# A change to a kernel

A Trainium2 kernel in raw Bass. Each change is traced through the code before it is run; then its result is given, and at the end why.

## The inputs

From the reference program:

~~~python
D_MODEL = 1024
BATCH = 1
SEQ = 256
DEPTH = 2
GRID_W = 64
CTX_LEN = 256
N_MIXERS = 2
N_HEADS = 16
HEAD_DIM = D_MODEL // N_HEADS
NA_KH = 8
NA_KW = 16
NA_QCB = NA_KW
NA_KCB = 2 * NA_KW
WA_KV_HEADS = 4
WA_GROUPS = N_HEADS // WA_KV_HEADS
WA_WINDOW = 128
WA_BLOCK = 128
D_FF = 2816
FFN_RES = 0.5
ROPE_BASE = 10000.0
N_MOD = 9
ALPHA = (2 * DEPTH) ** 0.25
BETA = (8 * DEPTH) ** -0.25
LN_EPS = 1e-5
NEG_INF = -1e30
N_NA_LAYERS = (DEPTH + 1) // 2
N_WA_LAYERS = DEPTH // 2
SGU_HEADS = 4
SGU_HEAD_DIM = 64
SGU_W = SGU_HEADS * SGU_HEAD_DIM
CHUNK = 128
FNET_GROUPS = 4
FNET_GROUP_DIM = 64
FNET_W = FNET_GROUPS * FNET_GROUP_DIM
MLA_HEADS = 4
QK_NOPE_DIM = 128
QK_ROPE_DIM = 64
QK_DIM = QK_NOPE_DIM + QK_ROPE_DIM
V_DIM = 128
Q_LORA = 256
KV_LORA = 128
MLA_W = MLA_HEADS * V_DIM
Q_BLOCK = 128
ROPE_THETA = 10000.0
OFF_U = 0
OFF_V = OFF_U + SGU_W
OFF_F = OFF_V + SGU_W
OFF_Q = OFF_F + FNET_W
OFF_KV = OFF_Q + Q_LORA
OFF_KR = OFF_KV + KV_LORA
N_EXPERTS = 16
EPS = 1e-6
def setup_inputs(seed=0):
    out = dict(first_inputs(seed))
    for name, value in second_inputs(seed + 1).items():
        if name != "x":
            out[name + "_2"] = value
    return out
def setup_inputs(seed=0):
    import zlib
    import numpy as np
    out = dict(_drawn_inputs(seed))
    spreads = {}
    factors = {'ctx': 3.528,
     'b_mod': 7.356,
     'na_rpb': 8.0,
     'wa_sinks': 8.0,
     'ctx_2': 3.392,
     'b_ada_2': 4.233,
     'sgu_norm_2': 8.0,
     'b_sgu_2': 8.0,
     'q_lora_norm_2': 8.0,
     'kv_lora_norm_2': 8.0,
     'q_norm_2': 8.0,
     'k_norm_2': 8.0}
    for name, (base, spread) in spreads.items():
        noise = np.random.default_rng([zlib.crc32(name.encode()), seed]).standard_normal(out[name].shape)
        drawn = base * np.exp(spread * noise) if base else spread * noise
        out[name] = __import__('jax').numpy.asarray(drawn.astype(out[name].dtype))
    for name, factor in factors.items():
        out[name] = (out[name] * factor).astype(out[name].dtype)
    return out
~~~

## The kernel

This version passes the check below. Parts that the changes do not touch are left out, as marked.

~~~python
from collections import deque
from contextlib import ExitStack, contextmanager
import numpy as np
import concourse.bass as bass
from concourse import mybir
F32 = mybir.dt.float32
F32R = mybir.dt.float32r
ALU = mybir.AluOpType
ACT = mybir.ActivationFunctionType
AXX = mybir.AxisListType.X
ds = bass.ds
P = 128
D = 1024
KD = D // P
S = 256
C = 256
# ... lines 17 to 22 stand in the diff
HALVES = ((0, 12), (12, 10))
GRID_W = 64
ROWS = S // GRID_W
HEADS = 16
HD = 64
# ... lines 28 to 33 left out
RING = 4
AHEAD = 3
# ... lines 36 to 38 left out
RIDERS = (
# ... lines 40 to 42 left out
     (("w_mod", 1, 1, 2, 2, 2), ("w_ada_2", 1, 2, 1, 1, 1)), (("w_mod", 1, 4, 1, 2, 4),)),
# ... lines 44 to 50 stand in the diff
RING_SLOTS = ((5, 6, 0, 1, 2, 3, 4), (7, 5, 6, 0, 1, 2, 3, 4))
EXPERT_UNIT = 4096
N_EXP = 16
# ... lines 54 to 129 left out
        self.sems, self.n, self.var, self.last = sems, dict(start), {}, None
# ... lines 131 to 134 left out
    def next(self, key, k=1):
        self.n[key] = self.n.get(key, 0) + k
        return self.sem(key), self.value(key)
    def peek(self, key, more=0):
        return self.sem(key), self.value(key, more)
    def filled(self, b):
        return self.sems[f"bank_ready{b}"], self.value(f"bank_read{b}")
    def mark(self, key, k=1):
        self.last = self.next(key, k)
        return self.last[0], k
# ... lines 145 to 150 left out
        before = dict(self.n)
# ... lines 152 to 163 left out
        self.last = None
SEMS = (
# ... lines 166 to 171 left out
    + [f"mod_used{q}" for q in range(4)]
# ... lines 173 to 179 stand in the diff
       "slots_ready", "gate_used", "up_used", "silu_ready", "hid_ready", "hid_turned", "kv_ready", "rope_half", "mixed", "gate_root"]
# ... lines 181 to 189 left out
    for half, (_, nf) in enumerate(HALVES):
        for kind, first, last, ridden in (("up", 1 - half, nf // 2, riders[2 * half]), ("down", 0, KD // 2, riders[2 * half + 1])):
# ... lines 192 to 198 left out
def build(nc, a, out):
    lay, _ = table_layout()
# ... lines 201 to 212 left out
    whi = new("whi", [P, RING, UNIT], F32R)
    wlo = new("wlo", [P, RING, UNIT], F32R)
    xin_at = top[0]
    xhi = new("xhi", [P, KD, T], F32R)
    xlo = new("xlo", [P, KD, T], F32R)
# ... lines 218 to 222 left out
    mod = new("mod", [P, 3, 72, 2])
    conds = new("conds", [P, 2, KD, 32])
    tmp = new("tmp", [P, 4, T])
    mb = new("mb", [P, KD, 2])
    small = new("small", [P, 64])
    eps_ln, eps_rms, eps_eps = small[:, 61:62], small[:, 62:63], small[:, 63:64]
    sinks, nsinks = small[:, 8:24], small[:, 24:40]
    KB = 1024
    hsum = tmp[:, 3, :]
    vrow = at("vrow", [P, 4, P], F32, big)
    xtok = at("xtok", [P, 4, D], F32, big + 2 * KB)
    hhi = at("hhi", [P, 12, T], F32R, big)
    hlo = at("hlo", [P, 12, T], F32R, big + 24 * KB)
    hm = at("hm", [P, KD, T], F32, big + 48 * KB)
# ... lines 237 to 239 left out
    aohi = at("aohi", [P, KD, T], F32R, big)
    aolo = at("aolo", [P, KD, T], F32R, big + 16 * KB)
# ... lines 242 to 254 left out
    gate_row = tables[:, lay["dft_n"][0]:lay["dft_n"][0] + D]
# ... lines 256 to 302 left out
    def tab(name, *cols):
        at0, w = lay[name]
        return tables[:, at0:at0 + w] if not cols else tables[:, at0 + cols[0]:at0 + cols[1]]
    def v(name, i=0, n=None):
        tile, row, cnt = VEC[name]
        return vec[:, tile, row + i:row + i + (cnt - i if n is None else n)]
    MOD_IN = (0, 1, 0, 2)
    def mcol(m, j, k, g):
        return mod[:, MOD_IN[m], j * KD + k, g:g + 1]
    SHIFT1, SCALE1, GATE1, SHIFT2, SCALE2, GATE2, SHIFT3, SCALE3, GATE3 = range(9)
    with ExitStack() as ctx:
        s = {name: ctx.enter_context(nc.semaphore(name)) for name in SEMS}
        bank = [ctx.enter_context(nc.psum_tensor(f"bank{b}", [P, T], F32)) for b in range(8)]
# ... lines 316 to 334 left out
        WA_COMING = {0: ("q", 2, 0, KD), 1: ("q", 3, 0, KD), 2: ("k", 1, 0, KD // 2), 3: ("k", 1, KD // 2, KD), 4: ("q", 4, 0, KD),
# ... lines 336 to 382 left out
            def unit(src, width):
                slot = unit_no[0] % RING
                unit_no[0] += 1
                sp.wait_ge(*n.next("split_ready"))
                kt, cols = src.shape[1], src.shape[2]
                dst = raw[:, slot, 0:kt * cols].rearrange("p (k c) -> p k c", k=kt)
                sp.dma_start(dst, src).then_inc(s[f"raw_full{slot}"], 16)
# ... lines 390 to 518 left out
        def _(pe):
            n = Counts(s, {"split_ready:use": RING, "macs_done": MACS_AHEAD})
            use_no = [0]
            pe.sem_inc(s["units_done"], RING)
# ... lines 523 to 525 left out
            def acquire(b):
                pe.wait_ge(*n.next(f"bank_read{b}:free"))
# ... lines 528 to 531 left out
            def unit():
                slot = use_no[0] % RING
                use_no[0] += 1
                pe.wait_ge(*n.next("split_ready:use"))
                return slot
# ... lines 537 to 549 left out
            def first_mods():
                for i in range(FIRST_BLOCKS):
# ... lines 552 to 559 left out
                    evacuated(i)
# ... lines 561 to 567 stand in the diff
                    wh, wl = (w[:, slot, k * P:(k + 1) * P] for w in (whi, wlo))
                    o = bank[b][:, cols]
# ... lines 570 to 576 stand in the diff
                for k in (2 * q, 2 * q + 1):
# ... lines 578 to 594 left out
            def first_products(banks, all_cols, before):
# ... lines 596 to 599 left out
                for k in range(KD):
                    pe.wait_ge(s["x_ready"], before + k + 1)
                    for b, slot in zip(banks, slots):
# ... lines 603 to 605 left out
                        pe.matmul(o, wh, xhi[:, k, cols], start=(k == 0), stop=False)
                        pe.matmul(o, wh, xlo[:, k, cols], start=False, stop=False)
# ... lines 608 to 619 stand in the diff
                    on_dve = m and rider[3] > 0
                    if kind == "down" and start == 0:
                        made = n.n.get("hidden_ready", 0)
                        n.next("hidden_ready", nf)
                        pe.wait_ge(s["hidden_ready"], made + nf // 2)
                    used = [0, 1, 2, 3] if kind == "up" else [0, 1]
                    loop = {"split_ready:use": 4 * reps, **{f"bank_read{b}:free": reps for b in used}, **{f"bank_read{b}:free": 1 for b in [6, 7] * m},
# ... lines 627 to 633 stand in the diff
                                pe.wait_ge(*n.next("cond_ready"))
                            if new_context:
                                pe.wait_ge(*n.next("ctx_loaded", 2 * 16))
                                for k in range(KD):
                                    acquire(4 + k % 2)
                                    for t in range(2):
                                        mm = pe.transpose(bank[4 + k % 2][:, t * P:(t + 1) * P], hm[:, 4 * t + k // 2, S + k % 2 * P:S + (k % 2 + 1) * P],
# ... lines 641 to 654 stand in the diff
                            else:
                                b, part = q // 2, q % 2
                                if part == 0:
                                    acquire(b)
# ... lines 659 to 665 stand in the diff
                acquire(5)
                for k in range(KD):
                    pe.wait_ge(*n.next("squared"))
# ... lines 669 to 676 left out
                    mm = pe.matmul(bank[4][:, c * P:(c + 1) * P], tab("ident")[0:32 * len(tiles), 32 * c:32 * c + 1].broadcast_to([32 * len(tiles), P]),
                                   tmp[0:32 * len(tiles), 0, 0:P], start=True, stop=True, skip_group_check=True)
# ... lines 679 to 681 left out
            def layer_norm(cols):
                pe.wait_ge(*n.next("h_ready"))
                acquire(4)
                pe.matmul(bank[4][:, cols], tab("mean_d"), hsum[:, cols], start=True, stop=True).then_inc(s["bank_ready4"], 1)
                inverse_root(cols)
# ... lines 687 to 748 left out
            def window():
# ... lines 750 to 762 left out
                def turn(b, kind, j):
                    acquire(b)
                    if kind == "v":
                        for t in range(4):
                            mm = pe.transpose(bank[b][:, t * P:(t + 1) * P], vF[:, t * P:(t + 1) * P], tab("ident"))
                    else:
                        mm = pe.matmul(bank[b][:, LAT], tab("rot"), roped(kind, j), start=True, stop=True)
                    mm.then_inc(s[f"bank_ready{b}"], 1)
# ... lines 771 to 779 left out
                for n_ in range(WA_STEPS):
# ... lines 781 to 817 left out
                    if n_ in WA_TURNS:
                        kind, t = WA_TURNS[n_]
                        pe.wait_ge(*made[kind, t])
# ... lines 821 to 826 stand in the diff
                        product(b, unit(), KD, 0, aohi, aolo, cols, True, True)
# ... lines 828 to 833 left out
            for k in range(KD):
# ... lines 835 to 838 left out
                mm.then_inc(s[f"bank_ready{b}"], 1)
            pe.wait_ge(*n.next("cond_ready"))
            for l in range(DEPTH):
                ctx_too = l < DEPTH - 1
# ... lines 843 to 866 stand in the diff
                for j, (lhs, rhs) in enumerate(pairs):
                    mm = pe.matmul(bank[b][rows, o], lhs, rhs, start=(j == 0), stop=(j == len(pairs) - 1), skip_group_check=True)
                if ready:
                    mm.then_inc(s[f"bank_ready{b}"], 1)
# ... lines 871 to 1129 left out
                def turn():
                    pe.wait_ge(*n.next("hid_ready", 2))
                    acquire(0)
                    for j in range(4):
                        mm = pe.transpose(bank[0][:, j * P:(j + 1) * P], hid[:, :].rearrange("p (a j) -> p j a", j=4)[:, j, :], tab("ident"))
                    mm.then_inc(s["hid_turned"], 1)
# ... lines 1136 to 1209 left out
        def _(act):
# ... lines 1211 to 1214 left out
            def own():
                if n.last is not None:
                    act.wait_ge(*n.last)
            def passed():
                act.sem_inc(s["act_passed"], 1)
            def split():
                if left[0] == 0:
                    return
                left[0] -= 1
                slot = split_no[0] % RING
                split_no[0] += 1
                act.wait_ge(*n.next(f"raw_full{slot}", 16 * (loads.popleft() if loads else 1)))
                act.wait_ge(*n.next("units_done:free"))
                act.activation(whi[:, slot, :], raw[:, slot, :], ACT.Copy).then_inc(*n.mark("hi_ready"))
            def units(k):
                for _ in range(k):
                    split()
                act.wait_ge(*n.next("units_done", k))
# ... lines 1233 to 1250 left out
            def mod_row(on_dve):
                if on_dve:
                    act.wait_ge(*n.next("row_summed", 4))
                else:
                    for q in range(4):
                        act.wait_ge(*n.next(f"mod_used{q}", KD))
                act.activation(mrow[:, :], bank[6][:, 0:MOD_COLS // 4], ACT.Copy).then_inc(*n.mark("bank_read6"))
                n.next("bank_read7")
            def input_of(src, scale, bias, cols, split_too=True):
                groups = [(g, c) for g, c in enumerate(GROUPS) if c.start < cols.stop]
                written = []
                for k in range(KD + 1):
                    if k < KD:
                        act.wait_ge(*n.next("scaled"))
# ... lines 1265 to 1268 left out
                        written.append(n.peek("act"))
# ... lines 1270 to 1275 stand in the diff
                for kind, half, start, times, reps, rider in ffn_loops(riders):
                    m = rider is not None
# ... lines 1278 to 1281 left out
                    for runs in (times,):
                        with n.loop(act, runs, strides(reps, **{f"bank_read{b}": reps for b in used}, **{f"bank_read{b}": 1 for b in [6, 7] * m},
                                                       **{f"mod_used{q}": KD * (m and not on_dve) for q in range(4)}, row_summed=4 * on_dve)):
                            for step_no in range(2 * reps):
# ... lines 1286 to 1291 stand in the diff
                                units(1)
                                if kind == "up":
                                    act.activation(tmp[:, f, cols], bank[2 * f][:, cols], ACT.Silu).then_inc(*n.mark(f"bank_read{2 * f}"))
# ... lines 1295 to 1297 left out
            def table_of(function):
                act.activation(small[:, 60:61], eps_rms, function)
# ... lines 1300 to 1305 left out
            def layer_norm(cols):
                n.next("bank_read4")
                table_of(ACT.Sqrt)
                for k in range(KD):
                    act.wait_ge(*n.next("centered"))
                    act.activation(hm[:, k, cols], h[:, k, cols], ACT.Square).then_inc(*n.mark("squared"))
                square_root(cols, eps_ln)
# ... lines 1313 to 1351 left out
            def window():
# ... lines 1353 to 1376 left out
                for n_ in range(WA_STEPS):
# ... lines 1378 to 1388 left out
                    if n_ % 4 == 3:
                        act.wait_ge(*n.next("out_half"))
                        act.wait_ge(*n.filled(7))
                        act.activation(outputs(aohi, j), bank[7][:, :].rearrange("p (e c) -> p e c", e=2), ACT.Copy).then_inc(*n.mark("ao_hi"))
# ... lines 1393 to 1399 stand in the diff
                        n.next(f"bank_read{b}")
# ... lines 1401 to 1410 left out
            for l in range(DEPTH):
                ctx_too = l < DEPTH - 1
                cols = slice(0, T) if ctx_too else LAT
# ... lines 1414 to 1436 stand in the diff
                for k in range(KD):
                    act.activation(hm[:, k, cols], h[:, k, cols], ACT.Square).then_inc(*n.mark("squared"))
                square_root(cols, eps_rms)
            def square(j, x, c):
                act.activation(sq[:, j, c], x, ACT.Square).then_inc(*n.mark("squared"))
# ... lines 1442 to 1607 left out
                            act.sem_inc(s["gate_moved"], 1)
# ... lines 1609 to 1630 left out
        def _(dve):
# ... lines 1632 to 1636 left out
            def own():
                if n.last is not None:
                    dve.wait_ge(*n.last)
# ... lines 1640 to 1648 left out
            def units(k):
                for _ in range(k):
                    split()
                dve.wait_ge(*n.next("units_done", k))
            def strides(times=1, **more):
                return {"hi_ready": 4 * times, "split_ready": 4 * times, "units_done": 4 * times, **more}
            def mod_columns(b, name, layer, block):
                m = layer if name == "w_mod" else 2 + layer
                bias = v(f"b_mod{layer}") if name == "w_mod" else v("b_ada", 48 * layer, 48)
                dve.wait_ge(*n.filled(b))
                own()
                dve.tensor_tensor(mod[:, MOD_IN[m], ds(block * KD, KD), :], bank[b][:, 0:16].rearrange("p (c g) -> p c g", g=2),
                                  bias[:, ds(block * KD, KD)].unsqueeze(2).broadcast_to([P, KD, 2]), ALU.add).then_inc(*n.mark(f"bank_read{b}"))
# ... lines 1662 to 1683 left out
            def finish_mods(m, plus_one=(), halved=()):
                for js, op, by in ((plus_one, ALU.add, 1.0), (halved, ALU.mult, 0.5)):
                    for j in js:
                        own()
                        x = mod[:, MOD_IN[m], j * KD:(j + 1) * KD, :]
                        dve.tensor_scalar(x, x, by, None, op).then_inc(*n.mark("dve"))
            def low(k, cols=slice(0, T)):
                dve.wait_ge(*n.next("xhi_ready"))
                dve.tensor_tensor(xlo[:, k, cols], hm[:, k, cols], xhi[:, k, cols].bitcast(F32), ALU.subtract).then_inc(*n.mark("x_ready"))
# ... lines 1693 to 1707 left out
                        dve.tensor_scalar(h[:, k, cols], h[:, k, cols], v("ln_b", (l * 3 + j) * KD + k, 1), ALPHA, ALU.add, ALU.mult)\
                            .then_inc(*n.mark("dve"))
            def add_tile(k, cols):
                own()
                x = hsum[:, cols].unsqueeze(1)
                dve.tensor_tensor(x, x, h[:, ds(k, 1), cols], ALU.add).then_inc(*n.mark("dve"))
            def residual(b, m, gate, k, cols):
                groups = GROUPS if cols.stop == T else (LAT,)
                for g, gc in enumerate(groups):
                    own()
                    x = h[:, ds(k, 1), gc]
# ... lines 1719 to 1725 stand in the diff
                    rides = rider is not None
# ... lines 1727 to 1732 stand in the diff
                    if adding and start == 0:
                        own()
                        dve.memset(hsum[:, cols], 0.0).then_inc(*n.mark("dve"))
                    with n.loop(dve, times, strides(reps, dve=own_steps, hidden_ready=2 * reps if kind == "up" else 0,
                                                    **{f"bank_read{b}": reps for b in used}, **{f"bank_read{b}": 1 for b in [6, 7] * rides},
                                                    **{f"mod_full{r}": 16 * KD // MOD_RING * rides for r in range(MOD_RING)},
# ... lines 1739 to 1744 stand in the diff
                                    row_slices(rider, sum(SLICES[reps][:u]), SLICES[reps][u])
                                dve.wait_ge(*n.next("units_done", 2))
# ... lines 1747 to 1761 left out
                            hi, lo = (y[:, ds(i * (2 * reps) + (2 * (start + rep) + f), 1), cols] for y in (hhi, hlo))
# ... lines 1763 to 1769 stand in the diff
                        if new_context and (kind, half, start) == ("up", 0, 0):
# ... lines 1771 to 1778 stand in the diff
                own()
                dve.reciprocal(tmp[0:rows, 0, 0:P], tmp[0:rows, 0, 0:P]).then_inc(*n.mark("root_ready"))
                dve.wait_ge(*n.filled(4))
# ... lines 1782 to 1804 stand in the diff
                    dve.scalar_tensor_tensor(h[:, k, cols], h[:, k, cols], v("ln_g", i + k, 1), bank[4][:, cols], ALU.mult, ALU.mult)\
# ... lines 1806 to 1814 left out
                        dve.tensor_scalar(h[:, k, cols], h[:, k, cols], v("ln_b", i + k, 1), None, ALU.add).then_inc(*n.mark("dve"))
# ... lines 1816 to 1824 left out
                        dve.tensor_copy(kN[:, pair % 2, :], bank[1][:, :]).then_inc(*n.mark("bank_read1"))
# ... lines 1826 to 1829 left out
                    dve.tensor_copy(vN[:, pair % 2, :, :], bank[5][:, :].rearrange("p (t c) -> p t c", c=P)).then_inc(*n.mark("bank_read5"))
# ... lines 1831 to 1882 left out
            def window():
# ... lines 1884 to 1920 left out
                for n_ in range(WA_STEPS):
# ... lines 1922 to 1931 left out
                    if n_ % 4 == 3:
                        dve.wait_ge(*n.next("ao_hi"))
                        dve.tensor_tensor(outputs(aolo, j), bank[7][:, :].rearrange("p (e c) -> p e c", e=2), outputs(aohi, j).bitcast(F32),
# ... lines 1935 to 1943 stand in the diff
                        units(1)
# ... lines 1945 to 1947 left out
                dve.sem_inc(*n.mark("h_ready"))
# ... lines 1949 to 1968 left out
            for l in range(DEPTH):
                ctx_too = l < DEPTH - 1
                cols = slice(0, T) if ctx_too else LAT
# ... lines 1972 to 1998 stand in the diff
                dve.sem_inc(*n.mark("h_ready"))
# ... lines 2000 to 2017 left out
            dve.sem_inc(*n.mark("h_ready"))
# ... lines 2019 to 2115 left out
                dve.sem_inc(*n.mark("x_ready", 2))
# ... lines 2117 to 2120 left out
                        dve.tensor_copy(gains[:, :, :], bank[1][:, 64:64 + 4 * KD].rearrange("p (a j) -> p a j", j=KD)).then_inc(*n.mark("bank_read1"))
# ... lines 2122 to 2131 left out
                            dve.tensor_tensor(xlo[:, i, cols], px[:, i, cols], xhi[:, i, cols].bitcast(F32), ALU.subtract).then_inc(*n.mark("x_ready"))
# ... lines 2133 to 2249 left out
                        dve.tensor_copy(outT[:, 0, half * 512:(half + 1) * 512], bank[4 + 2 * half][:, :]).then_inc(*n.mark("out_ready"))
# ... lines 2251 to 2253 left out
                dve.sem_inc(*n.mark("h_ready"))
# ... lines 2255 to 2259 left out
        def _(pool):
# ... lines 2261 to 2284 left out
            def ring_read():
                for q in range(4):
                    pool.wait_ge(*n.peek(f"mod_used{q}", MOD_RING))
            pool.memset(vrow[:, :, :], 0.0).then_inc(s["zeroed"], 1)
# ... lines 2289 to 2295 stand in the diff
                pool.memset(bt[i][:, :, :, S:T], 0.0)
            with n.loop(pool, 2, dict(bank_read7=4, bias_loaded=8 * 64, bias_ready=8)) as i:
                for f in range(4):
                    pool.wait_ge(*n.peek("bank_read7", -1))
# ... lines 2300 to 2377 left out
~~~

## The check

Each version is built for the chip and then run in the instruction-level simulator with its race detector on. The run must end, and the outputs must be finite and agree with the reference within bounds. A version can fail by a data race, a semaphore race, a deadlock, NaN or inf, wrong values, a read of memory that it has not written, or a refusal by the build. The simulator fills memory that was never written with NaN and refuses most reads of bytes that still belong to an earlier tile.

## Change 1, to the kernel above

~~~diff
--- before.py
+++ after.py
@@ -17,6 +17,7 @@
 T = S + C
 LAT, CTX = slice(0, S), slice(S, T)
 GROUPS = (LAT, CTX)
+NORM_BANKS = (4, 6)
 DEPTH = 2
 FF = 2816
 FT = FF // P
@@ -44,7 +45,7 @@
     ((("w_ada_2", 1, 0, 2, 2, 2), ("w_mod", 1, 8, 1, 1, 1)), (("w_ada_2", 0, 3, 1, 2, 2), ("w_mod", 1, 6, 1, 1, 2)),
      (("w_ada_2", 0, 0, 2, 2, 2), ("w_ada_2", 1, 5, 1, 1, 1)), (("w_ada_2", 0, 4, 1, 2, 4),)),
     ((("w_ada_2", 0, 2, 1, 0, 1), ("w_ada_2", 0, 5, 1, 0, 1)), (), (), ()))
-SLICES = {1: (4, 4, 0, 0), 2: (1, 2, 1, 2, 1, 1, 0, 0), 4: (1, 0, 1, 0, 1, 1, 0, 1, 0, 1, 1, 0, 1, 0, 0, 0)}
+SLICES = {1: (4, 4, 0, 0), 2: (1, 2, 1, 2, 1, 1, 0, 0), 4: (1, 0, 1, 1, 0, 1, 0, 1, 1, 0, 1, 1, 0, 0, 0, 0)}
 MACS_AHEAD = 8
 UNIT = 1024
 IN_W = 1216
@@ -173,7 +174,7 @@
     + ["macs_done", "row_summed"]
     + ["act", "dve", "pe_passed", "act_passed",
        "zeroed", "inputs_loaded", "tokens_loaded", "fold_loaded", "tables_loaded", "vec_ready", "cond_ready",
-       "out_ready", "out_copied", "gate_row", "gate_moved", "hm_ready", "scaled", "inverse_ready", "xhi_ready", "x_ready", "hidden_ready", "h_ready",
+       "out_ready", "out_copied", "gate_row", "gate_moved", "hm_ready", "scaled", "inverse_ready", "xhi_ready", "x_ready", "hidden_ready", "h_ready", "half_made", "lat_ready",
        "centered", "squared", "root_ready", "max_ready", "p_ready", "ao_hi", "stored",
        "bias_loaded", "bias_ready", "exp_ready", "out_half", "score_ready",
        "small_loaded", "ctx_loaded", "moe_in_ready", "q_ready", "ya_ready", "logits_moved", "softmax_in", "softmax_exp",
@@ -561,7 +562,7 @@
                     acquire(4)
                     passed()
                     turn_row(4, first_row)
-            def product(b, slot, kt, k0, hi, lo, cols, first, last, x_wait=False):
+            def product(b, slot, kt, k0, hi, lo, cols, first, last, x_wait=False, done="units_done"):
                 for k in range(kt):
                     if x_wait:
                         pe.wait_ge(*n.next("x_ready"))
@@ -570,7 +571,8 @@
                     pe.matmul(o, wh, hi[:, k0 + k, cols], start=(first and k == 0), stop=False)
                     pe.matmul(o, wh, lo[:, k0 + k, cols], start=False, stop=False)
                     mm = pe.matmul(o, wl, hi[:, k0 + k, cols], start=False, stop=(last and k == kt - 1))
-                mm.then_inc(s["units_done"], 1)
+                if done:
+                    mm.then_inc(s[done], 1)
             def mod_pair(q, name):
                 if q == 0:
                     acquire(6)
@@ -608,12 +610,84 @@
                         mm = pe.matmul(o, wl, xhi[:, k, cols], start=False, stop=(k == KD - 1))
                         if k == KD - 1:
                             mm.then_inc(s["units_done"], 1)
-            def input_tiles():
+            def input_tiles(halves=1):
                 before = n.n.get("x_ready", 0)
-                n.next("x_ready", KD)
+                n.next("x_ready", halves * KD)
                 return before
-            def up_down(cols, riders, new_cond=False, new_context=False):
-                before = input_tiles()
+            def mean_of(g):
+                pe.wait_ge(*n.next("h_ready" if g else "lat_ready"))
+                b = NORM_BANKS[g]
+                acquire(b)
+                pe.matmul(bank[b][:, GROUPS[g]], tab("mean_d"), hsum[:, GROUPS[g]], start=True, stop=True).then_inc(s[f"bank_ready{b}"], 1)
+            def half_squares(g):
+                acquire(5)
+                for k in range(KD):
+                    pe.wait_ge(*n.next("squared"))
+                    for c in (2 * g, 2 * g + 1):
+                        mm = pe.matmul(bank[5][32 * c:32 * c + 32, 0:P], tab("mean_d")[:, 0:32], hm[:, k, c * P:(c + 1) * P],
+                                       start=(k == 0), stop=(k == KD - 1), skip_group_check=True)
+                        if k == KD - 1:
+                            mm.then_inc(s[f"square_sum{c}"], 1)
+            def half_root(g):
+                rows, b = slice(HD * g, HD * g + HD), NORM_BANKS[g]
+                pe.wait_ge(*n.next("root_ready"))
+                acquire(b)
+                for c in (2 * g, 2 * g + 1):
+                    mm = pe.matmul(bank[b][:, c * P:(c + 1) * P], tab("ident")[rows, 32 * c:32 * c + 1].broadcast_to([HD, P]),
+                                   tmp[rows, 0, 0:P], start=True, stop=True, skip_group_check=True)
+                    if c == 2 * g:
+                        mm.then_inc(s["bank_ready5"], 1)
+                mm.then_inc(s[f"bank_ready{b}"], 1)
+            def stop_by_halves(tiles, lat_banks, ctx_banks, hi, lo, turn=None):
+                slots = []
+                for parts, b in zip(tiles, lat_banks):
+                    acquire(b)
+                    for j, (k0, kt) in enumerate(parts):
+                        slots.append(unit())
+                        product(b, slots[-1], kt, k0, hi, lo, LAT, j == 0, j == len(parts) - 1,
+                                done="half_made" if j == len(parts) - 1 else None)
+                if turn:
+                    turn()
+                for i, (parts, b) in enumerate(zip(tiles, ctx_banks)):
+                    acquire(b)
+                    for j, (k0, kt) in enumerate(parts):
+                        product(b, slots[i * len(parts) + j], kt, k0, hi, lo, CTX, j == 0, j == len(parts) - 1)
+                        if i + j == 0:
+                            mean_of(0)
+                half_squares(0)
+                mean_of(1)
+                half_root(0)
+                half_squares(1)
+            def products_by_halves(banks, lat_only=None):
+                before = input_tiles(2)
+                slots = []
+                def tile(b, slot, g, k, last, done):
+                    wh, wl = (w[:, slot, k * P:(k + 1) * P] for w in (whi, wlo))
+                    o, c = bank[b][:, GROUPS[g]], GROUPS[g]
+                    pe.matmul(o, wh, xhi[:, k, c], start=(k == 0), stop=False, skip_group_check=True)
+                    pe.matmul(o, wh, xlo[:, k, c], start=False, stop=False, skip_group_check=True)
+                    mm = pe.matmul(o, wl, xhi[:, k, c], start=False, stop=last, skip_group_check=True)
+                    if last and done:
+                        mm.then_inc(s["units_done"], done)
+                for b in banks[:2]:
+                    acquire(b)
+                    slots.append(unit())
+                for g in range(2):
+                    for k in range(KD):
+                        pe.wait_ge(s["x_ready"], before + g * KD + k + 1)
+                        for j, b in enumerate(banks[:2]):
+                            tile(b, slots[j], g, k, k == KD - 1, g * (2 if lat_only and j else 1))
+                        if g == 0 and k == 2:
+                            half_root(1)
+                    if g == 0:
+                        b = lat_only or banks[2]
+                        acquire(b)
+                        slots.append(unit())
+                    if not (g and lat_only):
+                        for k in range(KD):
+                            tile(b, slots[2], g, k, k == KD - 1, g)
+            def up_down(cols, riders, new_cond=False, new_context=False, by_halves=False):
+                before = None if by_halves else input_tiles()
                 for kind, half, start, times, reps, rider in ffn_loops(riders):
                     nf = HALVES[half][1]
                     m = rider is not None
@@ -627,7 +701,10 @@
                             **{f"mod_full{r}": 16 * m * KD // MOD_RING for r in range(MOD_RING)}, "macs_done": rider[3] * KD if on_dve else 0}
                     with n.loop(pe, times, loop):
                         if kind == "up" and half == 0 and start == 0:
-                            first_products(range(3), cols, before)
+                            if by_halves:
+                                products_by_halves(range(3))
+                            else:
+                                first_products(range(3), cols, before)
                             acquire(3)
                             product(3, unit(), KD, 0, xhi, xlo, cols, True, True)
                             if new_cond:
@@ -641,14 +718,21 @@
                                                           tab("ident"))
                                     mm.then_inc(s[f"bank_ready{4 + k % 2}"], 1)
                             continue
+                        divided = cols.stop == T and (kind, half) == ("down", 1)
                         for u in range(4 * reps):
                             q = u % 4
                             if m and not on_dve:
                                 mod_pair(q, rider[0])
-                            if on_dve and u == 4 * reps - 1:
+                            if on_dve and u == 4 * reps - (4 if divided else 1):
                                 for r in range(MOD_RING):
                                     n.next(f"mod_full{r}", 16 * KD // MOD_RING)
                                 sum_row(rider[3])
+                            if divided and u == 4 * reps - 4:
+                                parts = [(k0, nf // 2) for k0 in (0, nf // 2)]
+                                if "tables_loaded" not in n.n:
+                                    pe.wait_ge(*n.next("tables_loaded", 16))
+                                stop_by_halves([parts, parts], (0, 1), (2, 3), hhi, hlo, mod_turn)
+                                break
                             if kind == "up":
                                 acquire(q)
                                 product(q, unit(), KD, 0, xhi, xlo, cols, True, True)
@@ -659,7 +743,7 @@
                                 if q == 1:
                                     pe.wait_ge(s["hidden_ready"], made + nf)
                                 product(b, unit(), nf // 2, part * (nf // 2), hhi, hlo, cols, part == 0, part == 1)
-                        if m:
+                        if m and not divided:
                             mod_turn()
             def inverse_root(cols):
                 tiles = range(cols.stop // P)
@@ -821,6 +905,12 @@
                         turn(6 if kind == "v" else 5, kind, t)
             def out_projection(cols):
                 evacuated(7)
+                if cols.stop == T:
+                    for b in (0, 1, 2, 3, 0, 1):
+                        acquire(b)
+                        product(b, unit(), KD, 0, aohi, aolo, cols, True, True)
+                    stop_by_halves([[(0, KD)], [(0, KD)]], (2, 3), (0, 1), aohi, aolo)
+                    return
                 with n.loop(pe, 2, {"split_ready:use": 4, **{f"bank_read{b}:free": 1 for b in range(4)}}):
                     for b in range(4):
                         acquire(b)
@@ -843,24 +933,21 @@
                 cols = slice(0, T) if ctx_too else LAT
                 if l == 0:
                     first_mods()
-                up_down(slice(0, T), RIDERS[2 * l], new_cond=l > 0)
+                up_down(slice(0, T), RIDERS[2 * l], new_cond=l > 0, by_halves=l > 0)
                 if l == 0:
-                    pe.wait_ge(*n.next("tables_loaded", 16))
-                layer_norm(slice(0, T))
-                before = input_tiles()
-                if l == 0:
-                    first_products(range(3), slice(0, T), before)
+                    products_by_halves(range(3))
                     neighbourhood()
                 else:
-                    first_products(range(2), slice(0, T), before)
-                    for b in (2, 3):
-                        acquire(b)
-                        product(b, unit(), KD, 0, xhi, xlo, LAT, True, True)
+                    products_by_halves(range(2), 2)
+                    acquire(3)
+                    product(3, unit(), KD, 0, xhi, xlo, LAT, True, True)
                     window()
                 out_projection(cols)
-                layer_norm(cols)
-                up_down(cols, RIDERS[2 * l + 1], new_context=l > 0)
-                layer_norm(cols)
+                if l:
+                    layer_norm(cols)
+                up_down(cols, RIDERS[2 * l + 1], new_context=l > 0, by_halves=l == 0)
+                if l:
+                    layer_norm(cols)
             def small_product(b, pairs, o=slice(0, T), rows=slice(0, P), acq=True, ready=True):
                 if acq:
                     acquire(b)
@@ -1270,6 +1357,39 @@
                     if k and split_too:
                         act.wait_ge(*written[k - 1])
                         act.activation(xhi[:, k - 1, cols], hm[:, k - 1, cols], ACT.Copy).then_inc(*n.mark("xhi_ready"))
+            def halves_modulated(m, scale):
+                for g, c in enumerate(GROUPS):
+                    written = []
+                    for k in range(KD + 1):
+                        if k < KD:
+                            act.wait_ge(*n.next("scaled"))
+                            act.activation(hm[:, k, c], h[:, k, c], ACT.Identity, bias=mb[:, k, g:g + 1], scale=mcol(m, scale, k, g)).then_inc(*n.mark("act"))
+                            written.append(n.peek("act"))
+                        if k:
+                            act.wait_ge(*written[k - 1])
+                            act.activation(xhi[:, k - 1, c], hm[:, k - 1, c], ACT.Copy).then_inc(*n.mark("xhi_ready"))
+                        if (g, k) == (0, 1):
+                            half_root(1)
+            def half_squares(g):
+                for k in range(KD):
+                    act.wait_ge(*n.next("centered"))
+                    act.activation(hm[:, k, GROUPS[g]], h[:, k, GROUPS[g]], ACT.Square).then_inc(*n.mark("squared"))
+            def half_root(g):
+                rows = slice(HD * g, HD * g + HD)
+                for c in (2 * g, 2 * g + 1):
+                    act.wait_ge(*n.next(f"square_sum{c}"))
+                act.activation(tmp[rows, 0, 0:P], bank[5][rows, 0:P], ACT.Sqrt, bias=eps_ln[rows, :]).then_inc(*n.mark("bank_read5"))
+            def stop_by_halves(early=0, late=AHEAD):
+                for b in NORM_BANKS:
+                    n.next(f"bank_read{b}", 2)
+                table_of(ACT.Sqrt)
+                for _ in range(early):
+                    split()
+                half_squares(0)
+                for _ in range(late):
+                    split()
+                half_root(0)
+                half_squares(1)
             def modulated(m, scale, cols):
                 input_of(h, lambda k, g: mcol(m, scale, k, g), lambda k, g: mb[:, k, g:g + 1], cols)
             def up_down(cols, riders, next_loads=()):
@@ -1286,6 +1406,14 @@
                                 f = step_no % 2
                                 if last and step_no == 2 * reps - 2:
                                     loads.extend(next_loads)
+                                if cols.stop == T and (kind, half) == ("down", 1) and step_no == 2 * reps - 2:
+                                    split()
+                                    n.next("units_done", 4)
+                                    mod_row(on_dve)
+                                    for b in range(4):
+                                        n.next(f"bank_read{b}")
+                                    stop_by_halves()
+                                    break
                                 units(1)
                                 if m and step_no == 2 * reps - 1:
                                     mod_row(on_dve)
@@ -1393,7 +1521,16 @@
                         n.next("bank_read7")
                     if n_ in WA_TURNS:
                         n.next("bank_read6" if WA_TURNS[n_][0] == "v" else "bank_read5")
-            def out_projection():
+            def out_projection(by_halves):
+                if by_halves:
+                    for b in (0, 1, 2, 3, 0, 1):
+                        units(1)
+                        n.next(f"bank_read{b}")
+                    n.next("units_done", 2)
+                    for b in range(4):
+                        n.next(f"bank_read{b}")
+                    stop_by_halves(1, 1)
+                    return
                 with n.loop(act, 2, strides(**{f"bank_read{b}": 1 for b in range(4)})):
                     for b in range(4):
                         units(1)
@@ -1414,23 +1551,25 @@
                 if l == 0:
                     split_input()
                 else:
-                    modulated(1, SCALE1, slice(0, T))
+                    halves_modulated(1, SCALE1)
                 up_down(slice(0, T), RIDERS[2 * l], WA_LOADS if l else ())
-                layer_norm(slice(0, T))
-                modulated(l, SCALE2, slice(0, T))
+                halves_modulated(l, SCALE2)
                 table_of(ACT.Exp)
                 if l == 0:
                     neighbourhood()
                 else:
                     window()
-                out_projection()
-                layer_norm(cols)
-                modulated(l, SCALE3, cols)
-                if l:
+                out_projection(not l)
+                if l == 0:
+                    halves_modulated(0, SCALE3)
+                else:
+                    layer_norm(cols)
+                    modulated(l, SCALE3, cols)
                     for b in (4, 5):
                         n.next(f"bank_read{b}", 4)
                 up_down(cols, RIDERS[2 * l + 1])
-                layer_norm(cols)
+                if l:
+                    layer_norm(cols)
             def rms_stat(cols):
                 table_of(ACT.Sqrt)
                 act.wait_ge(*n.next("h_ready"))
@@ -1719,7 +1858,68 @@
                     last = g == len(groups) - 1
                     dve.scalar_tensor_tensor(x, bank[b][:, gc].unsqueeze(1), mod[:, MOD_IN[m], ds(gate * KD + k, 1), g], x, ALU.mult, ALU.add)\
                         .then_inc(*n.mark(f"bank_read{b}" if last else "dve"))
-            def up_down(cols, m, gate, riders, norm, gate_rides=False, new_context=False):
+            def halved_residual(g, b, m, gate, k):
+                gc = GROUPS[g]
+                own()
+                x = h[:, k:k + 1, gc]
+                dve.scalar_tensor_tensor(x, bank[b][:, gc].unsqueeze(1), mod[:, MOD_IN[m], gate * KD + k:gate * KD + k + 1, g], x, ALU.mult, ALU.add)\
+                    .then_inc(*n.mark(f"bank_read{b}"))
+                add_tile(k, gc)
+            def center(g):
+                b, c = NORM_BANKS[g], GROUPS[g]
+                dve.wait_ge(*n.filled(b))
+                own()
+                for k in range(KD):
+                    dve.tensor_tensor(h[:, k, c], h[:, k, c], bank[b][:, c], ALU.subtract).then_inc(*n.mark("centered"))
+                own()
+                dve.sem_inc(*n.mark(f"bank_read{b}"))
+            def half_reciprocal(g):
+                x = tmp[HD * g:HD * g + HD, 0, 0:P]
+                dve.wait_ge(*n.next("bank_read5"))
+                own()
+                dve.reciprocal(x, x).then_inc(*n.mark("root_ready"))
+            def stop_by_halves(ks, parts, lat_banks, ctx_banks, m, gate, norm, then, finish, early=0, rider=None):
+                for _ in range(early):
+                    split()
+                for b, k in zip(lat_banks, ks):
+                    dve.wait_ge(*n.next("half_made"))
+                    halved_residual(0, b, m, gate, k)
+                own()
+                dve.sem_inc(*n.mark("lat_ready"))
+                if rider:
+                    n.next("bank_read6")
+                    mod_columns(7, *rider)
+                finish()
+                i = norm * KD
+                modulated_bias(i, *then)
+                center(0)
+                for j, (b, k) in enumerate(zip(ctx_banks, ks)):
+                    dve.wait_ge(*n.next("units_done", parts))
+                    halved_residual(1, b, m, gate, k)
+                    if j:
+                        own()
+                        dve.sem_inc(*n.mark("h_ready"))
+                    if not early:
+                        split()
+                half_reciprocal(0)
+                center(1)
+                for g, c in enumerate(GROUPS):
+                    b = NORM_BANKS[g]
+                    dve.wait_ge(*n.filled(b))
+                    for k in range(KD + 2):
+                        if k < KD:
+                            dve.scalar_tensor_tensor(h[:, k, c], h[:, k, c], v("ln_g", i + k, 1), bank[b][:, c], ALU.mult, ALU.mult)\
+                                .then_inc(*n.mark("scaled"))
+                            if k == KD - 1:
+                                own()
+                                dve.sem_inc(*n.mark(f"bank_read{b}"))
+                        if k > 1:
+                            low(k - 2, c)
+                        if (g, k) == (0, 2):
+                            half_reciprocal(1)
+                    if g == 0:
+                        split()
+            def up_down(cols, m, gate, riders, norm, gate_rides=False, new_context=False, stop=None):
                 scale_residual(cols, *norm)
                 more = 1 if cols.stop == T else 0
                 for kind, half, start, times, reps, rider in ffn_loops(riders):
@@ -1727,6 +1927,7 @@
                     on_dve = rides and rider[3] > 0
                     used = [0, 1, 2, 3] if kind == "up" else [0, 1]
                     adding = kind == "down" and half == 1
+                    divided = stop and adding
                     own_steps = 2 * reps if kind == "up" else (2 * more + 2 * adding) * reps
                     if gate_rides and kind == "down" and half == 0 and start == 0:
                         finish_mods(m, (), (gate,))
@@ -1739,6 +1940,10 @@
                                                     macs_done=rider[3] * KD if on_dve else 0, row_summed=4 * on_dve)) as i:
                         for step_no in range(2 * reps):
                             rep, f = step_no // 2, step_no % 2
+                            if divided and step_no == 2 * reps - 2:
+                                split()
+                                stop_by_halves((KD - 2, KD - 1), 2, (0, 1), (2, 3), m, gate, *stop, rider=(rider[0], rider[1], rider[2]))
+                                break
                             if on_dve:
                                 for u in (2 * step_no, 2 * step_no + 1):
                                     split()
@@ -1763,7 +1968,7 @@
                             dve.tensor_copy(hi, x).then_inc(*n.mark("dve"))
                             own()
                             dve.tensor_tensor(lo, x, hi.bitcast(F32), ALU.subtract).then_inc(*n.mark("hidden_ready"))
-                        if rides:
+                        if rides and not divided:
                             if not on_dve:
                                 ring_passed()
                             mod_columns(7, *rider[0:2], i + rider[2])
@@ -1771,8 +1976,9 @@
                             for k in range(KD):
                                 dve.wait_ge(*n.filled(4 + k % 2))
                                 dve.tensor_copy(h[:, k, CTX], bank[4 + k % 2][:, 0:S]).then_inc(*n.mark(f"bank_read{4 + k % 2}"))
-                own()
-                dve.sem_inc(*n.mark("h_ready"))
+                if not stop:
+                    own()
+                    dve.sem_inc(*n.mark("h_ready"))
             def reciprocal_root(cols):
                 rows = cols.stop // 4
                 dve.wait_ge(*n.next("bank_read5"))
@@ -1782,23 +1988,22 @@
             def norm_read():
                 own()
                 dve.sem_inc(*n.mark("bank_read4"))
-            def layer_norm(cols, l, j, then=None, finish=None):
+            def modulated_bias(i, m, shift, scale):
+                bias = v("ln_b", i, KD).unsqueeze(2).broadcast_to([P, KD, 2])
+                own()
+                dve.tensor_tensor(mb[:, :, :], bias, mod[:, MOD_IN[m], scale * KD:(scale + 1) * KD, :], ALU.mult).then_inc(*n.mark("dve"))
+                own()
+                dve.tensor_tensor(mb[:, :, :], mb[:, :, :], mod[:, MOD_IN[m], shift * KD:(shift + 1) * KD, :], ALU.add)\
+                    .then_inc(*n.mark("dve"))
+            def layer_norm(cols, l, j, then=None):
                 dve.wait_ge(*n.filled(4))
                 own()
                 for k in range(KD):
                     dve.tensor_tensor(h[:, k, cols], h[:, k, cols], bank[4][:, cols], ALU.subtract).then_inc(*n.mark("centered"))
                 norm_read()
-                if finish:
-                    finish()
                 i = (l * 3 + j) * KD
                 if then:
-                    m, shift, scale = then
-                    bias = v("ln_b", i, KD).unsqueeze(2).broadcast_to([P, KD, 2])
-                    own()
-                    dve.tensor_tensor(mb[:, :, :], bias, mod[:, MOD_IN[m], scale * KD:(scale + 1) * KD, :], ALU.mult).then_inc(*n.mark("dve"))
-                    own()
-                    dve.tensor_tensor(mb[:, :, :], mb[:, :, :], mod[:, MOD_IN[m], shift * KD:(shift + 1) * KD, :], ALU.add)\
-                        .then_inc(*n.mark("dve"))
+                    modulated_bias(i, *then)
                 reciprocal_root(cols)
                 own()
                 def scaled(k, key):
@@ -1935,9 +2140,16 @@
                                           ALU.subtract).then_inc(*n.mark("bank_read7"))
                     if n_ in WA_TURNS:
                         turned(6 if WA_TURNS[n_][0] == "v" else 5, *WA_TURNS[n_])
-            def out_projection(cols, m):
+            def out_projection(cols, m, stop=None):
                 scale_residual(cols, m, 0)
                 dve.memset(hsum[:, cols], 0.0).then_inc(*n.mark("dve"))
+                if stop:
+                    for k in range(KD - 2):
+                        units(1)
+                        residual(k % 4, m, GATE2, k, cols)
+                        add_tile(k, cols)
+                    stop_by_halves((KD - 2, KD - 1), 1, (2, 3), (0, 1), m, GATE2, *stop, early=1)
+                    return
                 more = 1 if cols.stop == T else 0
                 with n.loop(dve, 2, strides(dve=4 * more + 4, **{f"bank_read{b}": 1 for b in range(4)})) as i:
                     for b in range(4):
@@ -1972,27 +2184,24 @@
                 if l == 0:
                     finish_mods(0, (SCALE1,))
                     modulate(0, SHIFT1, SCALE1)
-                    up_down(slice(0, T), 0, GATE1, RIDERS[0], (0, None), True)
-                    finish = lambda: finish_mods(0, (SCALE2,))
+                    up_down(slice(0, T), 0, GATE1, RIDERS[0], (0, None), True, stop=(0, (0, SHIFT2, SCALE2), lambda: finish_mods(0, (SCALE2,))))
                 else:
-                    up_down(slice(0, T), 1, GATE1, RIDERS[2], (0, 2))
-                    finish = lambda: (finish_mods(1, (SCALE2, SCALE3)), finish_mods(2, (1, 4)))
-                layer_norm(slice(0, T), l, 0, (l, SHIFT2, SCALE2), finish)
+                    up_down(slice(0, T), 1, GATE1, RIDERS[2], (0, 2),
+                            stop=(3, (1, SHIFT2, SCALE2), lambda: (finish_mods(1, (SCALE2, SCALE3)), finish_mods(2, (1, 4)))))
                 if l == 0:
                     neighbourhood()
                 else:
                     window()
-                out_projection(cols, l)
-                layer_norm(cols, l, 1, (l, SHIFT3, SCALE3), None if l else lambda: finish_mods(0, (SCALE3,)))
+                out_projection(cols, l, None if l else (1, (0, SHIFT3, SCALE3), lambda: finish_mods(0, (SCALE3,))))
                 if l:
+                    layer_norm(cols, l, 1, (l, SHIFT3, SCALE3))
                     finish_mods(3, (1, 4))
                     for name in ("qn", "qr"):
                         own()
                         dve.tensor_scalar(v(name), v(name), QK_DIM ** -0.5, None, ALU.mult).then_inc(*n.mark("dve"))
-                up_down(cols, l, GATE3, RIDERS[2 * l + 1], (l, 1), True, new_context=l > 0)
-                if l == 0:
-                    layer_norm(cols, 0, 2, (1, SHIFT1, SCALE1), lambda: finish_mods(1, (SCALE1,), (GATE1,)))
-                else:
+                up_down(cols, l, GATE3, RIDERS[2 * l + 1], (l, 1), True, new_context=l > 0,
+                        stop=None if l else (2, (1, SHIFT1, SCALE1), lambda: finish_mods(1, (SCALE1,), (GATE1,))))
+                if l:
                     layer_norm(cols, 1, 2)
             def rms_modulate(m, scale, cols, split_too):
                 own()
@@ -2289,7 +2498,7 @@
             ride(RIDERS[0])
             ring_read()
             pool.wait_ge(*n.next("inputs_loaded", N_LOADS * 16))
-            pool.wait_ge(*n.next("x_ready", 2 * KD))
+            pool.wait_ge(*n.next("x_ready", 3 * KD))
             n.next("bank_read7", sum(times for half in RIDERS[0] for _, _, _, times, _, _ in half))
             rpb = a["rpb"]
             for i in range(2):
~~~

### Trace

1. The hunks in order.
 - Constants: `NORM_BANKS = (4, 6)`; `SLICES[4]` reordered; semaphores `half_made` and `lat_ready` added.
 - TensorE: `product(..., done=)`; new `mean_of`, `half_squares`, `half_root`, `stop_by_halves`, `products_by_halves` (banks 0-6, `tmp` rows, `hm`, `hsum`, `xhi`/`xlo`). `up_down`, `out_projection` and the layer loop call them.
 - ScalarE: `halves_modulated`, `half_squares`, `half_root`, `stop_by_halves`, with counter bookkeeping.
 - VectorE: `halved_residual`, `center`, `half_reciprocal`, `stop_by_halves`, `modulated_bias`; `up_down` and `out_projection` take `stop`.
 - Pool: the `x_ready` wait goes from 2*KD to 3*KD.

2. Which loops are divided? For the printed riders, `("w_mod", 1, 4, 1, 2, 4)` and `("w_ada_2", 0, 4, 1, 2, 4)` run once with reps 4, so `u` runs 0-15 and the break comes at u=12, step 6. The machine loop runs once, so the break is not repeated by a stride. RIDERS[0]'s last rider is left out. RIDERS[3] runs with `LAT`, so `cols.stop == T` is false there.

3. Are all row slices issued before the break? VectorE runs u=0..11. The first 12 entries of the new tuple are 1,0,1,1,0,1,0,1,1,0,1,1, which sum to 8 = KD. TensorE's `sum_row` moves to u=12, after them. ScalarE's `mod_row` follows one `split()` and waits on `row_summed`; `mod_turn` sits between the LAT and CTX products. That chain has no back edge.

4. Do FFN split counts agree? At step 6 each splitter is 3 ahead: units 0-14 are split. ScalarE does 1 + late 3 = 4. VectorE does 1, then 2 in the CTX loop, then 1 after g=0, also 4. TensorE holds units 12-15 through the LAT pass, and only the CTX products increment `units_done`, 4 times. ScalarE's late split of unit 16 reuses slot 0 after unit 12's CTX product, so no slot is overwritten between the passes.

5. And in `out_projection`? Eight units: six `units(1)` split indices 3-8; ScalarE adds 1 early and 1 late (9, 10). VectorE adds `early=1` and the g=0 split. Both end at 11 = 8 + 3. Index 9 needs unit 5 done, already waited for; index 10 needs unit 6, the first CTX product. ScalarE's counts for banks 0,1,2,3 are 3,3,2,2; VectorE's marks are k=0..5 (2,2,1,1) plus LAT on 2,3 and CTX on 0,1, the same.

6. Can the norm chain form a cycle? VectorE: `half_made` twice, `lat_ready`, `center(0)`, two CTX residuals, `h_ready`, `half_reciprocal(0)`, `center(1)`. TensorE: first CTX product, `mean_of(0)`, remaining CTX, `half_squares(0)`, `mean_of(1)`, `half_root(0)`, `half_squares(1)`. ScalarE: squares 0, splits, root 0, squares 1. VectorE's CTX split needs `hi_ready`, which ScalarE gives after squares 0, which need only `center(0)`. `half_root(0)` needs `root_ready`, given before `center(1)`. No wait points backward.

7. The second half crosses into the next products. ScalarE runs `half_root(1)` at (0,1), after xhi tile 0. VectorE at (0,2) calls `low(0)`, then `half_reciprocal(1)`, needing `bank_read5`; the square sums come from `half_squares(1)`, queued before any product. TensorE runs `half_root(1)` after k=2, and VectorE's later g=0 tiles do not need it. The third unit is split by VectorE after g=0, exactly where TensorE takes it. This order runs to the end.

8. Bank counts: bank 4 and bank 6 each get `mean_of` and `half_root` fills, against reads by `center` and the scaling. Bank 5 is acquired twice and read twice; `acquire(5)` in `half_squares(1)` waits for the Sqrt of rows 0-63, so the bank never has two engines at once. VectorE's `n.next("bank_read6")` accounts for `mod_row`. The lines where the undivided loop counts that are left out.

9. Does a second `start=True` destroy partial sums? In `products_by_halves`, CTX's k=0 clears the written bits of the whole bank, as the Trainium skill's PSUM page says, while LAT columns sit there finished. Only bits are cleared, not data, and LAT receives no further accumulation. In `half_squares` the two interleaved groups are in different 32-partition quadrants, where the zero regions are independent.

10. `units_done` in the new products: 1+1+1 for three banks; with `lat_only`, 1 and `2 if lat_only and j`, again 3. Bank 2's LAT tile completes before that increment because TensorE's matmuls complete in program order.

11. Memory reuse. `tmp[rows, 0, 0:P]` halves are on disjoint partitions. ScalarE overwrites `hm[:, k, c]` only after `scaled`, which follows the square sums. `hm` starts at big+48 KB, above `hhi`/`hlo` and `aohi`/`aolo`. VectorE changes `h` again only after `low`, which waits `xhi_ready`, which follows `act.wait_ge(*written[k - 1])`. `mb` is rewritten after the same chain. h's final scaled write is already covered by `own()` at `k == KD - 1`.

12. Operands: `half_root(1)` takes rows 64-127 with ident columns 64 and 96, each selecting a row within them. The K=64 tile starts at partition 64, which is legal. `eps_ln[rows, :]` matches.

13. Does Pool start the bias memsets too soon? `x_ready` gains 8 from the input and 8 per half, so 24 marks the last `low`; 3*KD matches. TensorE uses `input_tiles(2)`, 16 each. `h_ready` is still once per norm, so any left-out wait on it keeps its count. Left-out SP waits cannot be checked.

14. `tables_loaded` is now awaited before the first `tab("mean_d")` use at u=12. The issue point is left out; nothing printed makes that load wait for the FFN's end. The indices 0,1,2,3 for `ln_g` match the old l*3+j, and `mod_columns` precedes `finish()`, so block 4 exists before the +1.

15. No fault follows from the printed lines. The riskiest access is the CTX pass reusing weight slots already used for LAT; the CTX-only `units_done` closes it. The forecast is a pass, with the left-out loop bookkeeping and SP waits as the remaining risk.

Verdict before the run: it passes the check (chance of passing: 77 in 100).

### Result

The version failed with a data race.

~~~text
PsumBankConflict: PSUM bank conflict (core 0): DVE READ(bank1) and the earlier PE WRITE(bank1) both use PSUM bank 1, partitions 0-31, and nothing orders them: the earlier instruction is PE instruction #3312 and engine DVE is only synchronized with PE instructions through #3288.
Prior Instruction I-5213 :  PE Matmult out=[dt.float32@bank1_set+256:[[512, 128], [1, 256]]] in=[dt.float32r@xhi_53_set+3840:[[4096, 128], [1, 256]], dt.float32r@wlo_52_set+2944:[[4096, 128], [1, 128]]] start_tensor_calc=False stop_tensor_calc=True tile_size=(128, 128) tile_position=(0, 0)  update:S[units_done]++1
Current Instruction I-19207 : DVE TensorTensor wait:S[bank_read0]>=33 out=[dt.float32@tmp_59_set+1024:[[2048, 128], [1, 512]]] in=[dt.float32@tmp_59_set:[[2048, 128], [1, 512]], dt.float32@bank1_set:[[512, 128], [1, 512]]] op=AluOpType.mult  update:S[bank_read1]++1
~~~

## Trying a fix

The prior PE write goes to `bank1`, but its `wlo` offset 2944 is slot 2, k 7, and its `xhi` offset 3840 is tile 7 of `CTX`. A slot 2 weight fits `slots[2]`, likely the third unit, since the FFN blocks take slots from 0. In `products_by_halves` the change sets `b = lat_only or banks[2]` only when `g == 0`. At g=1 the loop `for j, b in enumerate(banks[:2])` rebinds `b` to 1, so `tile(b, slots[2], ...)` sends the third CTX product into bank 1. PE #3312 is 24 matmuls (8 tiles of 3) past #3288, the end of bank 1's own product, through which DVE is synchronized. DVE's multiply therefore reads bank 1 while the third product lands, and bank 2's CTX half is never written. The third tile must name its bank in both passes; naming it in the call does so and leaves the acquire untouched.

~~~diff
--- before.py
+++ after.py
@@ -686,5 +686,5 @@
                     if not (g and lat_only):
                         for k in range(KD):
-                            tile(b, slots[2], g, k, k == KD - 1, g)
+                            tile(lat_only or banks[2], slots[2], g, k, k == KD - 1, g)
             def up_down(cols, riders, new_cond=False, new_context=False, by_halves=False):
                 before = None if by_halves else input_tiles()
~~~

With the bank named in the call, the third unit writes bank 2 in both passes, which was acquired before its LAT half, and bank 1 is final at its own `units_done` increment. No semaphore count, wait or buffer changes. With `lat_only` the second pass is still skipped, so that use is unaffected. The remaining risk is a second fault in the long half-by-half norm chain, later in layer 1 or in left-out counts, which this race could have hidden. Chance of passing: 82 in 100.

The patched version passed the check.

The run bears out the destination of the third tile: with only that argument changed, the race is gone and the outputs agree. The patched version was not run on a chip. The patch cures the fault and gives up no overlap. "reads bank 1 while the third product lands" is too strong: the message calls the PE write "earlier" and says that nothing orders the two. That the slots count from 0 in each FFN block rests on left-out lines.

## Why change 1 failed

The rule is that two engines may not use one PSUM bank and quadrant without an order between them. It comes from the message and the Trainium skill's PSUM page. Before the change, `first_products` paired banks and slots in `zip(banks, slots)` and covered all columns in one pass.

A chip would be harmed: `start=(k == 0)` overwrites the finished CTX product, and an overlap can raise `PSUM_COLLISION` (not run).

The trace in hindsight. Step 10 is where it slipped: "1+1+1 for three banks" counted the increments of `units_done` and assumed that each came from its own bank. The count is right, the destination is not. Step 7 stopped at the first half's third unit, "exactly where TensorE takes it", and no step ran the second trip with the value of `b`. Writing out `b` for `range(3)` shows it: 0, 1, then 2 at g=0; 0, 1, and still 1 at g=1.

Step 9 is right about the LAT columns and about `half_squares`, but it took each bank to receive one CTX group, while bank 1 receives two. With `lat_only`, `if not (g and lat_only)` skips the bad call, so that call site is sound. Step 15's "No fault follows from the printed lines" is false, since the rebinding of `b` stands in the diff. Its account of the weight slots is not disputed by the message, and the patched version leaves them as they were, but it left the remaining risk to lines that are not printed.

To carry over. When a tile loop is split into halves, write out the value of every bank variable on each trip: a name set under a first-trip condition and reused as a loop variable points elsewhere on the second trip, even though the semaphore counts still add up.
